# A change to a kernel

A Trainium2 kernel in Tile for eight cores. Each change is traced through the code before it is run; then its result is given, and at the end why.

## The inputs

From the reference program:

~~~python
D_MODEL = 1024
BATCH = 1
SEQ = 256
DEPTH = 1
DEC_BATCH = 1
DEC_SEQ = 512
PAST_LEN = 128
GRID_W = 64
D_MIX = D_MODEL
D_ATTN = D_MIX // 2
D_CONV = D_MIX - D_ATTN
HEAD_DIM = 64
N_HEADS = D_ATTN // HEAD_DIM
NA_ROWS_MAX = 8
NA_COLS = 16
CONV_WIDTH = 31
N_GROUPS = 4
EXPERTS_PER_GROUP = 8
N_EXPERTS = N_GROUPS * EXPERTS_PER_GROUP
TOP_K = 2
D_EXPERT = D_MODEL // 2
MOE_BLOCK = 128
EPS = 1e-6
D_IN = 3 * D_ATTN + 2 * D_CONV
kernel_name = 'hymba_natten_conformer_hmoe_encoder'
_drawn_inputs = setup_float32
def setup_float32(seed: int = 0) -> dict:
    key = jax.random.key(0)
    ks = jax.random.split(key, 24)
    f32 = jnp.float32
    nrm = lambda k, s, sc: jax.random.normal(k, s, f32) * sc
    return {
        'x_prompt': nrm(ks[0], (BATCH, SEQ, D_MODEL), 1.0),
        'x_sample': nrm(ks[1], (DEC_BATCH, DEC_SEQ, D_MODEL), 1.0),
        'norm1_g': 1.0 + nrm(ks[2], (DEPTH, D_MODEL), 0.02),
        'w_in': nrm(ks[3], (DEPTH, D_MODEL, D_IN), D_MODEL ** -0.5),
        'rpb': nrm(ks[4], (DEPTH, N_HEADS, 2 * NA_ROWS_MAX - 1, 2 * NA_COLS - 1), 0.1),
        'attn_out_g': 1.0 + nrm(ks[5], (DEPTH, D_ATTN), 0.02),
        'conv_w': nrm(ks[6], (DEPTH, CONV_WIDTH, D_CONV), CONV_WIDTH ** -0.5),
        'conv_b': nrm(ks[7], (DEPTH, D_CONV), 0.02),
        'conv_ln_g': 1.0 + nrm(ks[8], (DEPTH, D_CONV), 0.02),
        'conv_ln_b': nrm(ks[9], (DEPTH, D_CONV), 0.02),
        'conv_out_g': 1.0 + nrm(ks[10], (DEPTH, D_CONV), 0.02),
        'w_out': nrm(ks[11], (DEPTH, D_MIX, D_MODEL), D_MIX ** -0.5),
        'norm2_g': 1.0 + nrm(ks[12], (DEPTH, D_MODEL), 0.02),
        'w_group': nrm(ks[13], (DEPTH, D_MODEL, N_GROUPS), D_MODEL ** -0.5),
        'b_group': nrm(ks[14], (DEPTH, N_GROUPS), 0.01),
        'w_expert': nrm(ks[15], (DEPTH, N_GROUPS, D_MODEL, EXPERTS_PER_GROUP), D_MODEL ** -0.5),
        'b_expert': nrm(ks[16], (DEPTH, N_GROUPS, EXPERTS_PER_GROUP), 0.01),
        'w_e_gate': nrm(ks[17], (DEPTH, N_EXPERTS, D_MODEL, D_EXPERT), D_MODEL ** -0.5),
        'w_e_up': nrm(ks[18], (DEPTH, N_EXPERTS, D_MODEL, D_EXPERT), D_MODEL ** -0.5),
        'w_e_down': nrm(ks[19], (DEPTH, N_EXPERTS, D_EXPERT, D_MODEL), D_EXPERT ** -0.5),
        'final_g': 1.0 + nrm(ks[20], (D_MODEL,), 0.02),
    }
def setup_float32(seed=0):
    import zlib
    import numpy as np
    out = dict(_drawn_inputs(seed))
    spreads = {}
    factors = {'conv_ln_g': 2.76,
     'conv_out_g': 2.671,
     'b_group': 15.766,
     'b_expert': 15.764,
     'final_g': 8.711,
     'attn_out_g': 4.898,
     'conv_ln_b': 5.516,
     'norm2_g': 3.916}
    for name, (base, spread) in spreads.items():
        noise = np.random.default_rng([zlib.crc32(name.encode()), seed]).standard_normal(out[name].shape)
        drawn = base * np.exp(spread * noise) if base else spread * noise
        out[name] = __import__('jax').numpy.asarray(drawn.astype(out[name].dtype))
    for name, factor in factors.items():
        out[name] = (out[name] * factor).astype(out[name].dtype)
    return out
def setup_inputs():
    return {k: jnp.asarray(v).astype(jnp.bfloat16) for k, v in setup_float32(0).items()}
~~~

## The kernel

This version passes the check below. Parts that the changes do not touch are left out, as marked.

~~~python
from contextlib import ExitStack
import numpy as np
import concourse.bass as bass
import concourse.tile as tile
from concourse import mybir
from concourse.replica_groups import PhysicalAddress, get_dma_mask_from_physical, logical_to_physical_core_id
F32 = mybir.dt.float32
F16 = mybir.dt.float16
BF = mybir.dt.bfloat16
I32 = mybir.dt.int32
U32 = mybir.dt.uint32
ALU = mybir.AluOpType
AF = mybir.ActivationFunctionType
AX = mybir.AxisListType
GROUPS = [list(range(8))]
EPS = 1e-6
NEG = -60000.0
CAP = 128
BIG = 1024.0
def input_shard_spec():
    c8 = ("core_a", "core_b", "hbm")
    return {
        "rpb": (None, c8, None, None),
        "conv_w": (None, None, c8),
        "conv_b": (None, c8),
    }
def _consts():
# ... lines 28 to 32 left out
    pp[127 - ((i // 8) % 4 * 32 + i // 32 * 8 + i % 8), i] = 1.0
    masks = []
    for t in (0, 1, 3):
        col = 16 * t + 15 - (i % 16)
        cs = np.clip(col - 8, 0, 48)[:, None]
        key = (16 * t - 8 + np.arange(32))[None, :]
        masks.append(np.where((key >= cs) & (key < cs + 16), 0.0, NEG))
    for t in range(2):
        col = 32 * t + 31 - (i % 32)
        cs = np.clip(col - 8, 0, 48)[:, None]
        key = (32 * t - 8 + np.arange(48))[None, :]
        masks.append(np.where((key >= cs) & (key < cs + 16), 0.0, NEG))
    iota = np.broadcast_to(1.0 + i[None, :], (128, 128))
    tok = ((i // 16) * 96 + i % 16)[:, None] + 16 * np.arange(6)[None, :]
    parts = [
        ("ident", eye), ("idst", np.tile(np.eye(64), (2, 1))), ("perm_s", ps), ("perm_p", pp),
        ("ms0", masks[0]), ("ms1", masks[1]), ("ms2", masks[2]), ("mp0", masks[3]), ("mp1", masks[4]),
        ("iota", iota), ("tri", (i[:, None] <= i[None, :]).astype(float)), ("ones", np.ones((128, 128))),
        ("tok", tok - BIG), ("blk", np.tile(np.eye(16), (8, 1))), ("ord", np.broadcast_to(3.0 - np.arange(4), (128, 4))),
# ... lines 52 to 57 left out
def kernel(tc, ins, outs):
    nc = tc.nc
    V, S, T, G, Y = nc.vector, nc.scalar, nc.tensor, nc.gpsimd, nc.sync
    x_s, x_p = ins["x_sample"][0], ins["x_prompt"][0]
    out_p, out_s = outs[0][0], outs[1][0]
    cnp, coff = _consts()
    ctx = ExitStack()
# ... lines 65 to 67 left out
    dp = ctx.enter_context(tc.tile_pool(name="dram", bufs=1, space=bass.MemoryType.DRAM))
# ... lines 69 to 72 left out
    cst = kp.tile([128, cnp.shape[1]], F16, name="cst")
    def C(n):
        return cst[:, coff[n][0]:coff[n][0] + coff[n][1]]
    ident, iota, ones16 = C("ident"), C("iota"), C("ones")
    ybuf = wk.tile([128, 1024], F32, name="ybuf")
    hbuf = wk.tile([128, 1024], BF, name="hbuf")
    y, hb = ybuf[0:96], hbuf[0:96]
    xt = [ybuf[:, 512 * i:512 * i + 512].bitcast(BF) for i in range(2)] + [p1.tile([128, 1024], BF, name=f"x{i}") for i in range(2, 6)]
    wraw = p1.tile([128, 8, 5, 64], BF, name="wraw")
    wv = ins["w_in"][0].rearrange("(k p) (s c) -> p k s c", p=128, s=5)
    def load_x(i):
        if i < 4:
            src = x_s.rearrange("(r i c) f -> i r c f", r=8, i=4)[i]
        else:
            src = x_p.rearrange("(r i c) f -> i r c f", r=4, i=2)[i - 4]
        Y.dma_start(out=xt[i][:], in_=src)
    def load_w(s):
        Y.dma_start(out=wraw[:, :, s, :], in_=wv[:, :, s, bass.ds(pid_y * 64, 64)])
    rp = p1.tile([15, 80], BF, name="rp")
    V.memset(rp[:], 0.0)
    pk = p1.tile([48, 128], BF, name="pk")
    V.memset(pk[:], 0.0)
    pk1 = p1.tile([8, 128], BF, name="pk1")
    cwv = ins["conv_w"][0]
    load_x(0)
    S.dma_start(out=pk1[:], in_=ins["norm1_g"][0].rearrange("(k p) -> k p", p=128))
    G.dma_start(out=rp[:, 24:55], in_=ins["rpb"][0][0])
    S.dma_start(out=cst[:, 0:192], in_=cst_d[:, 0:192])
# ... lines 101 to 103 left out
    G.dma_start(out=pk[8:24, 0:64], in_=cwv[0:31:2, :])
    G.dma_start(out=pk[8:23, 64:128], in_=cwv[1:31:2, :])
    G.dma_start(out=pk[24:28, :], in_=ins["conv_out_g"][0].rearrange("(k p) -> k p", p=128))
    G.dma_start(out=pk[28:32, :], in_=ins["attn_out_g"][0].rearrange("(k p) -> k p", p=128))
# ... lines 108 to 114 left out
    scr_s = dp.tile([15, 16, 32], BF, name="scr_s")
    scr_p = dp.tile([7, 32, 48], BF, name="scr_p")
    G.dma_start(out=scr_s[:], in_=bass.AP(rp[:].tensor, rp[:].offset + 16, [list(rp[:].ap[0]), [1, 16], [1, 32]]))
    rq = rp[4:11, :]
    G.dma_start(out=scr_p[:], in_=bass.AP(rq.tensor, rq.offset, [list(rq.ap[0]), [1, 32], [1, 48]]))
    Y.dma_start(out=cst[:, 192:], in_=cst_d[:, 192:])
    bs = p1.tile([128, 8, 32], BF, name="bs")
    bp = p1.tile([128, 4, 48], BF, name="bp")
    sa = scr_s[:]
    Y.dma_start(out=bs[:], in_=bass.AP(sa.tensor, sa.offset, [[32, 128], [512, 8], [1, 32]]))
    sa = scr_p[:]
    Y.dma_start(out=bp[:], in_=bass.AP(sa.tensor, sa.offset, [[48, 128], [1536, 4], [1, 48]]))
    cb = wk.tile([128, 64], BF, name="cb")
    Y.dma_start(out=cb[:], in_=ins["conv_b"][:, :].to_broadcast([128, 64]))
    g2k = wk.tile([128, 8], BF, name="g2k")
    wrb = wk.tile([128, 288], BF, name="wrb")
    xo = wk.tile([96, 1024], BF, name="xo")
    lng = wk.tile([96, 512], BF, name="lng")
    lnb = wk.tile([96, 512], BF, name="lnb")
    fg = wk.tile([96, 1024], BF, name="fg")
    g2r = wk.tile([96, 1024], BF, name="g2r")
    rb = wk.tile([96, 36], BF, name="rb")
    Y.dma_start(out=lng[:], in_=ins["conv_ln_g"][:, :].to_broadcast([96, 512]))
    Y.dma_start(out=lnb[:], in_=ins["conv_ln_b"][:, :].to_broadcast([96, 512]))
    Y.dma_start(out=xo[0:64], in_=x_s.rearrange("(t s) f -> t s f", t=4)[:, bass.ds(pid_y * 16, 16), :])
    Y.dma_start(out=xo[64:96], in_=x_p.rearrange("(t s) f -> t s f", t=2)[:, bass.ds(pid_y * 16, 16), :])
    def late_params():
        Y.dma_start(out=g2k[:], in_=ins["norm2_g"][0].rearrange("(p k) -> p k", k=8))
        Y.dma_start(out=wrb[:, 0:32], in_=ins["w_group"][0].rearrange("(p k) g -> p (k g)", k=8))
        Y.dma_start(out=wrb[:, 32:288].rearrange("p (g x) -> p g x", g=4),
                    in_=ins["w_expert"][0].rearrange("g (p k) e -> p g (k e)", k=8))
        Y.dma_start(out=rb[:, 0:4], in_=ins["b_group"][:, :].to_broadcast([96, 4]))
        Y.dma_start(out=rb[:, 4:36], in_=ins["b_expert"][:, :, :].rearrange("l g e -> l (g e)").to_broadcast([96, 32]))
        Y.dma_start(out=g2r[:], in_=ins["norm2_g"][:, :].to_broadcast([96, 1024]))
        Y.dma_start(out=fg[:], in_=ins["final_g"][:].unsqueeze(0).to_broadcast([96, 1024]))
    hist = []
    def wload(out, in_, hold=None):
        d = Y.dma_start(out=out, in_=in_)
        if hold is not None:
            tc.add_manual_dep(d.ins, hold.ins.name,
                              mybir.DependencyInfo(mybir.DependencyClass.Sync, mybir.DependencyReason.DATA), reason="hold")
        if len(hist) >= 4:
            tc.add_manual_dep(d.ins, hist[-4].ins.name,
                              mybir.DependencyInfo(mybir.DependencyClass.Sync, mybir.DependencyReason.DATA), reason="pace")
        hist.append(d)
    wo_r = wk.tile([128, 8, 1024], BF, name="wo_r")
# ... lines 161 to 165 left out
    zero = wk.tile([128, 1024], BF, name="zero")
    V.memset(zero[:], 0.0)
    accD = dp.tile([768, 1024], BF, name="accD")
    wgA = kp.tile([128, 4, 8, 512], BF, name="wgA")
    wuA = kp.tile([128, 4, 8, 512], BF, name="wuA")
    wdA = kp.tile([128, 4, 4, 1024], BF, name="wdA")
    def expert(g, hold=None, part=slice(0, 3)):
        e = bass.ds(pid_y + 8 * g, 1)
        for a, key, kk in ((wgA[:, g], "w_e_gate", 8), (wuA[:, g], "w_e_up", 8), (wdA[:, g], "w_e_down", 4))[part]:
            src = ins[key][0][e].rearrange("e (k p) f -> p (e k) f", p=128)
            for h in range(4):
                wload(a[:, kk // 4 * h:kk // 4 * (h + 1), :], src[:, kk // 4 * h:kk // 4 * (h + 1), :], hold)
# ... lines 178 to 180 left out
    mhalf = kp.tile([128, 1], F32, name="mhalf")
    G.memset(mhalf[:], -0.5)
    onesb = kp.tile([128, 1], F16, name="onesb")
    G.memset(onesb[:], 1.0)
    zz = p1.tile([128, 832], F16, name="zz")
    G.memset(zz[:], 0.0)
    warm = p1.tile([128, 512], BF, name="warm")
    V.memset(warm[:], 0.0)
    ident32 = kp.tile([128, 128], F32, name="ident32")
    identb = kp.tile([128, 128], BF, name="identb")
    HD = kp.tile([128, 6, 1024], BF, name="HD")
    def after(a, b):
        tc.add_manual_dep(a.ins, b.ins.name,
                          mybir.DependencyInfo(mybir.DependencyClass.NoSync, mybir.DependencyReason.DATA), reason="order")
    sumT = kp.tile([128, 6, 96], BF, name="sumT")
    junkw = kp.tile([128, 1], F32, name="junkw")
    def rpow(dst, mean, pool, tag, n=96):
        t = pool.tile([n, 1], F32, name=f"rp{tag}", bufs=2)
        G.tensor_scalar(t[:], mean, EPS, None, ALU.add)
        G.tensor_tensor(dst, t[:], mhalf[0:n], ALU.pow)
    ET = mybir.EngineType
    order = ExitStack()
    order.enter_context(tc.manual_schedule(engines={ET.PE, ET.Activation, ET.DVE, ET.Pool}))
    hT = p1.tile([128, 8, 768], F16, name="hT")
    wf = wraw[:].bitcast(F16)
    send_a = wk.tile([64, 8, 96], F16, name="send_a")
    send_c = wk.tile([128, 6, 64], F16, name="send_c")
    ra8 = wk.tile([64, 8, 96], F16, name="ra8")
    rc = wk.tile([96, 8, 64], F16, name="rc")
    psx = ExitStack()
    ps = psx.enter_context(tc.psum_pool(name="ps1", bufs=1))
    if True:
        wps = ps.tile([128, 512], F32, name="pc", bufs=1)
# ... lines 214 to 216 left out
        g1t = kp.tile([128, 8], F32, name="g1t")
        def g1_cols():
            V.tensor_copy(identb[:], ident)
            gkp = ps.tile([128, 8], BF, name="tp", bufs=2)
            T.transpose(gkp[:], pk1[:], identb[0:8, 0:8])
            V.tensor_copy(g1t[:], gkp[:])
        def fold(s, e):
            e.tensor_tensor(wf[:, :, s], wraw[:, :, s], g1t[:].unsqueeze(2).to_broadcast([128, 8, 64]), ALU.mult)
        xns = {}
        def norm_a(i):
            ss = p1.tile([128, 1], F32, name="ss", bufs=3)
            S.activation(hbuf[:], xt[i][:], AF.Square, scale=1.0 / 32, accum_out=ss[:])
            rs = p1.tile([128, 1], F32, name="rs", bufs=3)
            rpow(rs[:], ss[:], p1, "x", 128)
            xns[i] = rs
        def norm_b(i):
            xn = p1.tile([128, 1024], F16, name="xn", bufs=2)
            V.tensor_scalar(xn[:], xt[i][:], xns[i][:], None, ALU.mult)
            tp = ps.tile([128, 8, 128], F16, name="tp", bufs=2)
            for k in range(8):
                T.transpose(tp[:, k, :].rearrange("p (a r c) -> p r a c", r=8 if i < 4 else 4, c=8),
                            xn[:, 128 * k:128 * k + 128], ident)
            xns[i] = tp
        def busy(n):
            for _ in range(n):
                T.matmul(wps[:], warm[:, 0:128], warm[:], start=True, stop=True)
        def norm_c(i):
            (S.copy if i >= 3 else V.tensor_copy)(hT[:, :, 128 * i:128 * i + 128], xns[i][:])
        qT = p1.tile([64, 768], F16, name="qT")
        kT = p1.tile([64, 768], F16, name="kT")
        def proj_qk(j):
            pq = ps.tile([128, 512], F32, name="ot" if j == 2 else "mm", bufs=2 if j == 2 else 3)
            for k in range(8):
                T.matmul(pq[:, 0:256], wf[:, k, 0:2, :], hT[:, k, 256 * j:256 * j + 256], start=(k == 0), stop=(k == 7))
            return pq
        def proj_z(j, pq):
            o, n = 256 * j, 256
            pz = ps.tile([128, 512], F32, name="mm", bufs=3)
            na = 4 if j < 2 else 8
            nr = 8 if j < 2 else 4
            for k in range(8):
                T.matmul(pz[:, 0:n], wf[:, k, 3:5, :], hT[:, k, o:o + n].rearrange("p (a r c) -> p r a c", a=na, c=8),
                         start=(k == 0), stop=(k == 7))
            return o, n, na, nr, pq, pz
        def proj_out(j, st):
# ... lines 262 to 264 left out
            th = p1.tile([64, 256], F32, name="th", bufs=2)
            S.activation(th[:], pz[64:128, 0:n], AF.Tanh, scale=0.5)
            w = 8 * na
            for half, d in ((0, 15), (64, 14)):
                zo = d + (32 * j if j < 2 else 544)
                dst = zz[half:half + 64, zo:zo + 64 * (nr - 1) + w]
                dst = bass.AP(dst.tensor, dst.offset, [list(dst.ap[0]), [64, nr], [1, w]])
                V.scalar_tensor_tensor(dst, th[:].rearrange("p (r c) -> p r c", r=nr), 1.0,
                                       pz[0:64, 0:n].rearrange("p (r c) -> p r c", r=nr), ALU.add, ALU.mult)
        pv = ps.tile([128, 8, 64], F32, name="ot", bufs=2)
        vt = p1.tile([128, 8, 64], F16, name="vt")
        blocks = {}
        spec = [("s", 8, 24), ("s", 24, 40), ("s", 40, 56), ("s", 0, 8), ("s", 56, 64), ("p", 24, 40), ("p", 0, 24), ("p", 40, 64)]
        def vproj(bs_):
            for b in bs_:
                w, c0, c1 = spec[b]
                nr = 8 if w == "s" else 4
                m = nr * (c1 - c0)
                o = (0 if w == "s" else 512) + nr * c0
                blocks[(w, c0, c1)] = (b, m)
                for k in range(8):
                    T.matmul(pv[0:m, b, :], hT[:, k, o:o + m], wf[:, k, 2, :], start=(k == 0), stop=(k == 7))
# ... lines 287 to 309 left out
        pkp = ps.tile([128, 48], BF, name="ot", bufs=2)
        T.transpose(pkp[:], pk[:], identb[0:48, 0:48])
        pkt = kp.tile([128, 48], F32, name="pkt")
# ... lines 313 to 325 left out
        cwh = p1.tile([128, 16], F16, name="cwh")
        G.tensor_scalar(cwh[:], pkt[:, 8:24], 0.5, None, ALU.mult)
        dg = p1.tile([128, 16, 64], F16, name="dg")
# ... lines 329 to 331 left out
        for n in range(3):
            t = p1.tile([128, 8, 32], F16, name=f"bms{n}")
            G.tensor_tensor(t[:], bs[:], C(f"ms{n}").unsqueeze(1).to_broadcast([128, 8, 32]), ALU.add)
            bm_s.append(t)
        for n in range(2):
            t = p1.tile([128, 4, 48], F16, name=f"bmp{n}")
# ... lines 338 to 342 left out
        pc = ps.tile([128, 6, 64], F32, name="pc", bufs=1)
        def conv(t):
            o = 128 * t if t < 4 else 544 + 128 * (t - 4)
            for i in range(16):
                T.matmul(pc[:, t, :], zz[:, o + 2 * i:o + 2 * i + 128], dg[:, i, :], start=(i == 0), stop=(i == 15))
        def conv_send():
            V.tensor_tensor(send_c[:], pc[:], cb[:].unsqueeze(1).to_broadcast([128, 6, 64]), ALU.add)
            with tc.collective(replica_groups=GROUPS, shared_outs=[rc[:]], sems=1) as cc:
                n2 = cc.remote_dma_broadcast_einops(rc[:], send_c[:], remote_sem=cc.sems[0],
                                                    rearrange="R (S q) t f -> S (t q) R f", sizes={"q": 16, "t": 6})
                cc.wait_inc(cc.sems[0], n2, acquire=[rc[:]])
        cT = wk.tile([128, 4, 96], F16, name="cT")
        g8 = kp.tile([64, 8], F32, name="g8")
        def cv1():
            V.tensor_scalar(c1[:], c5[:], s_c[:], 0.5, ALU.mult, ALU.mult)
            ctp = ps.tile([128, 4, 96], F16, name="pc", bufs=1)
            for k in range(4):
                T.transpose(ctp[:, k, :], c1[:, 128 * k:128 * k + 128], ident[0:96, 0:96])
            V.tensor_tensor(cT[:], ctp[:], pkt[:, 24:28].unsqueeze(2).to_broadcast([128, 4, 96]), ALU.mult)
            V.tensor_copy(g8[:, 0:8:2], pkt[0:64, 28:32])
            V.tensor_copy(g8[:, 1:8:2], pkt[64:128, 28:32])
        def cv2():
            for h in range(2):
                hs = slice(512 * h, 512 * h + 512)
                pm = ps.tile([128, 512], F32, name="mm", bufs=3)
                for k in range(4):
                    T.matmul(pm[0:96], cT[:, k, :], wo[:, 4 + k, hs], start=(k == 0), stop=(k == 3))
                V.tensor_tensor(y[:, hs], pm[0:96], xo[:, hs], ALU.add)
# ... lines 371 to 379 left out
        def att1(job):
            w, i, q, kk, nr, base, bm, bl = job
            lo, hi = bl[0][1], bl[1][2]
            nk = hi - lo
            a0 = lo - base
            sc = ps.tile([128, nr * nk], F32, name="mm", bufs=3)
            T.matmul(sc[:], C("perm_" + w), bm[:, :, a0:a0 + nk].rearrange("p r (a c) -> p a r c", c=8), start=True, stop=False)
            T.matmul(sc[:], q, kk[:, nr * lo:nr * hi], start=False, stop=True)
            return sc
        def att1b(job, sc):
            w, i, q, kk, nr, base, bm, bl = job
            nk = bl[1][2] - bl[0][1]
            nm = p1.tile([128, 1], F32, name="nm", bufs=4)
            V.tensor_reduce(nm[:], sc[:], AX.X, ALU.max, negate=True)
            pp = p1.tile([128, nr * nk], F16, name=f"pp{w}{nk}", bufs=3)
            rsum = p1.tile([128, 1], F32, name="rsum", bufs=4)
            S.activation(pp[:], sc[:], AF.Exp, bias=nm[:], accum_out=rsum[:])
            return pp, rsum
        def att2(job, st):
# ... lines 399 to 402 left out
            rr = p1.tile([128, 1], F32, name="rr", bufs=2)
            V.reciprocal(rr[:], rsum[:])
            pn = p1.tile([128, nr * nk], F16, name=f"pn{w}{nk}", bufs=3)
            G.tensor_scalar(pn[:], pp[:], rr[:], None, ALU.mult)
            pt = ps.tile([128, 2, 128], F16, name="tp", bufs=2)
# ... lines 408 to 411 left out
        def att2b(job, pt):
            w, i, q, kk, nr, base, bm, bl = job
            ptb = p1.tile([128, 2, 128], F16, name="ptb", bufs=2)
            ot = ps.tile([64, 128], F32, name="ot", bufs=2)
            for n, key in enumerate(bl):
                b, m = blocks[key]
                S.copy(ptb[0:m, n, :], pt[0:m, n, :])
            return ptb, ot
        def att3(job, st):
            w, i, q, kk, nr, base, bm, bl = job
            ptb, ot = st
            for n, key in enumerate(bl):
                b, m = blocks[key]
                T.matmul(ot[:], vt[0:m, b, :], ptb[0:m, n, :].rearrange("p (a r c) -> p r a c", r=nr, c=8), start=(n == 0), stop=(n == 1))
            if w == "s":
                S.copy(sav[:, 0:4, :, i, :], ot[:].rearrange("p (t r q) -> p t r q", t=4, r=2))
            else:
                ov = ot[:].rearrange("p (t r c q) -> p t r c q", t=2, r=2, c=2)
                for r in range(2):
                    (V.tensor_copy if r else S.copy)(sav[:, 4:6, r, 2 * i:2 * i + 2, :], ov[:, :, r])
        vproj(range(5))
        proj_out(2, st2)
# ... lines 434 to 449 left out
        g2f = wk.tile([128, 8], F32, name="g2f")
        wr = wk.tile([128, 8, 36], F32, name="wr")
        def rfold():
            G.tensor_copy(g2f[:], g2k[:])
            G.tensor_tensor(wr[:, :, 0:4], wrb[:, 0:32].rearrange("p (k g) -> p k g", k=8),
                            g2f[:].unsqueeze(2).to_broadcast([128, 8, 4]), ALU.mult)
            for g in range(4):
                G.tensor_tensor(wr[:, :, 4 + 8 * g:12 + 8 * g], wrb[:, 32 + 64 * g:96 + 64 * g].rearrange("p (k e) -> p k e", k=8),
                                g2f[:].unsqueeze(2).to_broadcast([128, 8, 8]), ALU.mult)
# ... lines 459 to 461 left out
        st = lnp.tile([96, 6], F32, name="st")
        mv = lnp.tile([96, 2], F32, name="mv")
        rsd = lnp.tile([96, 1], F32, name="rsd")
        c1 = lnp.tile([96, 512], F16, name="c1")
        c4 = lnp.tile([96, 512], F16, name="c4")
        c5 = lnp.tile([96, 512], F16, name="c5")
        sc4 = lnp.tile([96, 1], F32, name="sc4")
        s_c = lnp.tile([96, 1], F32, name="s_c")
        def ln1():
            V.bn_stats(st[:], rcf)
            V.bn_aggr(mv[:], st[:])
            rpow(rsd[:], mv[:, 1:2], lnp, "c")
        def ln2a():
            V.tensor_scalar(c1[:], rcf, mv[:, 0:1], rsd[:], ALU.subtract, ALU.mult)
            V.tensor_tensor(c1[:], c1[:], lng[:], ALU.mult)
        def ln2b():
            V.tensor_tensor(c1[:], c1[:], lnb[:], ALU.add)
            S.activation(c4[:], c1[:], AF.Tanh, scale=0.5)
        def ln3a():
            V.scalar_tensor_tensor(c5[:], c4[:], 1.0, c1[:], ALU.add, ALU.mult)
        def ln3b():
            S.activation(c4[:], c5[:], AF.Square, scale=2048 ** -0.5, accum_out=sc4[:])
            rpow(s_c[:], sc4[:], lnp, "c")
        for i in range(2, 9):
# ... lines 486 to 504 left out
        cv2()
    with tc.collective(replica_groups=GROUPS, shared_outs=[ra8[:]], sems=1) as cc:
        n1 = cc.remote_dma_broadcast_einops(ra8[:], send_a[:], remote_sem=cc.sems[0], rearrange="R p S f -> S p R f")
        cc.wait_inc(cc.sems[0], n1, acquire=[ra8[:]])
    rfold()
    pst.close()
    p2 = pst.enter_context(tc.sbuf_pool(name="p2", bufs=1))
    info = wk.tile([96, 8, 4], F16, name="info")
    if True:
        wps = ps.tile([128, 512], F32, name="pc", bufs=1)
        def keep_warm(n):
            for _ in range(n):
                T.matmul(wps[:], identb[:], wo_b, start=True, stop=True)
        wo_b = zero[:, 0:512]
        keep_warm(4)
        rag = p2.tile([128, 4, 96], F16, name="rag")
        for n in range(2):
            V.tensor_tensor(rag[64 * n:64 * n + 64], ra8[:, n:8:2, :], g8[:, n:8:2].unsqueeze(2).to_broadcast([64, 4, 96]), ALU.mult)
        asq = p2.tile([128, 4, 96], F16, name="asq")
        for n in range(2):
            S.activation(asq[64 * n:64 * n + 64], ra8[:, n:8:2, :], AF.Square)
        pss = ps.tile([96, 1], F32, name="ot", bufs=2)
        s_a = p2.tile([96, 1], F32, name="s_a")
        mss = p2.tile([96, 1], F32, name="mss")
        yss = p2.tile([96, 2], F32, name="yss")
        yT = p2.tile([128, 8, 96], F32, name="yT")
        pms = []
        for h in range(2):
            hs = slice(512 * h, 512 * h + 512)
            pm = ps.tile([128, 512], F32, name="mm", bufs=3)[0:96]
# ... lines 535 to 542 left out
        yg = p2.tile([96, 1024], F32, name="yg")
        keep_warm(3)
        for h in range(2):
            hs = slice(512 * h, 512 * h + 512)
            V.scalar_tensor_tensor(y[:, hs], pms[h], s_a[:], y[:, hs], ALU.mult, ALU.add)
            jy = p2.tile([96, 512], F32, name="jy", bufs=1)
            S.activation(jy[:], y[:, hs], AF.Square, scale=1.0 / 32, accum_out=yss[:, h:h + 1])
        G.tensor_tensor(yg[:, 512:1024], y[:, 512:1024], g2r[:, 512:1024], ALU.mult)
        V.tensor_tensor(yg[:, 0:512], y[:, 0:512], g2r[:, 0:512], ALU.mult)
        r2 = wk.tile([96, 1], F32, name="r2")
        ysum = p2.tile([96, 1], F32, name="ysum")
        yps = []
        for h in range(2):
            yp = ps.tile([128, 4, 96], F32, name="tp", bufs=2)
# ... lines 557 to 562 left out
        S.copy(yT[:, 4:8, :], yps[1][:])
        S.activation(hb[:, 0:512], yg[:, 0:512], AF.Copy, scale=r2[:])
        S.activation(hb[:, 512:1024], yg[:, 512:1024], AF.Copy, scale=r2[:])
        keep_warm(2)
        pl = ps.tile([96, 36], F32, name="ot", bufs=2)
        for k in range(8):
            T.matmul(pl[:], yT[:, k, :], wr[:, k, :], start=(k == 0), stop=(k == 7))
        L = p2.tile([96, 36], F32, name="L")
        V.scalar_tensor_tensor(L[:], pl[:], r2[:], rb[:], ALU.mult, ALU.add)
    psx.close()
    ngm = p2.tile([96, 1], F32, name="ngm")
    V.tensor_reduce(ngm[:], L[:, 0:4], AX.X, ALU.max, negate=True)
    ge = p2.tile([96, 4], F32, name="ge")
    gs = p2.tile([96, 1], F32, name="gs")
    S.activation(ge[:], L[:, 0:4], AF.Exp, bias=ngm[:], accum_out=gs[:])
    pen = p2.tile([96, 4], F32, name="pen")
    V.tensor_scalar(pen[:], L[:, 0:4], ngm[:], 0.0, ALU.add, ALU.is_lt)
    em = p2.tile([96, 4, 8], F32, name="em")
# ... lines 581 to 583 left out
    rgs = p2.tile([96, 1], F32, name="rgs")
    V.reciprocal(rgs[:], gs[:])
    top = p2.tile([96, 8], F32, name="top")
    V.max(top[:], emf)
    nv1 = p2.tile([96, 1], F32, name="nv1")
    V.tensor_scalar(nv1[:], top[:, 0:1], -1.0, None, ALU.mult)
    ee = p2.tile([96, 32], F32, name="ee")
    S.activation(ee[:], emf, AF.Exp, bias=nv1[:])
    gsel = p2.tile([96, 32], F32, name="gsel")
    den = p2.tile([96, 1], F32, name="den")
    V.scalar_tensor_tensor(gsel[:], emf, top[:, 1:2], ee[:], ALU.is_ge, ALU.mult, accum_out=den[:])
    rden = p2.tile([96, 1], F32, name="rden")
# ... lines 596 to 604 left out
    rt = wk.tile([128, 6, 4], F16, name="rt")
    with tc.collective(replica_groups=GROUPS, shared_outs=[HD[:], rt[:]], sems=3) as cc:
        n1 = cc.remote_dma_broadcast_einops(HD[:, :, 0:512], hb[:, 0:512], remote_sem=cc.sems[0], repeat="R (t q) f -> S (R q) t f", sizes={"q": 16, "t": 6})
        n2 = cc.remote_dma_broadcast_einops(rt[:], info[:], remote_sem=cc.sems[1], rearrange="R (t q) S f -> S (R q) t f", sizes={"q": 16, "t": 6})
        n3 = cc.remote_dma_broadcast_einops(HD[:, :, 512:1024], hb[:, 512:1024], remote_sem=cc.sems[2], repeat="R (t q) f -> S (R q) t f", sizes={"q": 16, "t": 6})
        cc.wait_inc(cc.sems[1], n2, acquire=[rt[:]])
        cc.wait_inc(cc.sems[0], n1, acquire=[HD[:, :, 0:512]])
        cc.wait_inc(cc.sems[2], n3, acquire=[HD[:, :, 512:1024]])
    pst.close()
    p4 = pst.enter_context(tc.sbuf_pool(name="p4", bufs=1))
    rcv = [p4.tile([128, 2, 1024], BF, name=f"rcv{n}") for n in range(3)]
    oall = wo_r[0:96]
    yhl = p4.tile([96, 2, 1024], BF, name="yhl")
    comb = ExitStack()
    cc = comb.enter_context(tc.collective(replica_groups=GROUPS, shared_outs=[r[:] for r in rcv], sems=3))
    p3s = ExitStack()
    p3 = p3s.enter_context(tc.sbuf_pool(name="p3", bufs=1))
    m16 = p3.tile([128, 6, 4], F16, name="m16")
    V.tensor_scalar(m16[:], rt[:], 0.0, None, ALU.is_gt)
    posm = p3.tile([128, 6, 4], F16, name="posm")
    cnt = p3.tile([128, 4], F32, name="cnt")
    ti = p3.tile([128, 6, 4, 2], F16, name="ti")
    V.tensor_copy(ti[:, :, :, 0], C("tok").unsqueeze(2).to_broadcast([128, 6, 4]))
    V.tensor_copy(ti[:, :, :, 1], rt[:])
    def pick_slots(pos, e=None):
        sel = p3.tile([128, 6, CAP], BF, name="sel", bufs=5)
        (e or V).tensor_tensor(sel[:], iota.unsqueeze(1).to_broadcast([128, 6, CAP]), pos.unsqueeze(2).to_broadcast([128, 6, CAP]), ALU.is_equal)
        return sel
    def slot_info(pi, sel, info_cols):
        for t in range(6):
            T.matmul(pi, sel[:, t, :], info_cols(t), start=(t == 0), stop=(t == 5))
    def slot_ids(pi):
        idx = p3.tile([128, 1], U32, name="idx", bufs=5)
        V.tensor_scalar(idx[:], pi[:, 0:1], BIG, None, ALU.add)
        gate = p3.tile([128, 1], F32, name="gate", bufs=5)
        V.tensor_copy(gate[:], pi[:, 1:2])
        return idx, gate
    def collect(sel, xp, n=None):
        for k in range(8):
            for t in range(6):
                a, b = xp[k // 4][:, k % 4, :], sel[:, t, :]
                if n is not None:
                    a, b = a.shape_from_register(n), b.shape_from_register(n)
                T.matmul(a, HD[:, t, 128 * k:128 * k + 128], b, start=(t == 0), stop=(t == 5))
    def keep(xp):
        xg = p3.tile([128, 8, 128], BF, name="xg", bufs=3)
        V.tensor_copy(xg[:, 0:4], xp[0][:])
        S.copy(xg[:, 4:8], xp[1][:])
        return xg
    def down(ps, hid, w, idx, gate):
        yb = p3.tile([128, 1024], BF, name="yb", bufs=2)
        for h in range(2):
            py = ps.tile([128, 512], F32, name="py", bufs=3)
            for f in range(4):
                T.matmul(py[:], hid[:, f, :], w(f, h), start=(f == 0), stop=(f == 3))
            if h:
                S.activation(yb[:, 512:1024], py[:], AF.Copy, scale=gate[:])
            else:
                V.tensor_scalar(yb[:, 0:512], py[:], gate[:], None, ALU.mult)
        G.indirect_dma_start(accD[:], bass.IndirectOffsetOnAxis(ap=idx[:], axis=0), yb[:], None,
                             bounds_check=767, oob_is_err=False)
    def gate_up(g, xg, acc, n=None):
        pg, pu = acc
        for dst, w in ((pg, wgA), (pu, wuA)):
            for f in range(4):
                for k in range(8):
                    a, b = dst[:, f, :], xg[:, k, :]
                    if n is not None:
                        a, b = a.shape_from_register(n), b.shape_from_register(n)
                    T.matmul(a, w[:, g, k, 128 * f:128 * f + 128], b, start=(k == 0), stop=(k == 7))
    def hidden(acc):
        pg, pu = acc
        sg = p3.tile([128, 4, 128], F32, name="sgl", bufs=2)
        S.activation(sg[:], pg[:], AF.Silu)
        hid = p3.tile([128, 4, 128], BF, name="hid", bufs=3)
        V.tensor_tensor(hid[:], sg[:], pu[:], ALU.mult)
        return hid
    def down_of(ps, g, hid, idx, gate):
        down(ps, hid, lambda f, h: wdA[:, g, f, 512 * h:512 * h + 512], idx, gate)
    key = p3.tile([128, 4], F32, name="key")
    kmx = p3.tile([128, 1], F32, name="kmx")
    oh = p3.tile([128, 4], F32, name="oh")
    xs = p3.tile([128, 3], F32, name="xs")
    jk = p3.tile([128, 4], F32, name="jk")
    pos5 = p3.tile([128, 6], F16, name="pos5")
    pos5f = p3.tile([128, 6], F32, name="pos5f")
    ti5 = p3.tile([128, 6, 2], F16, name="ti5")
    gt5 = p3.tile([128, 6], F32, name="gt5")
    def fullest():
        V.scalar_tensor_tensor(key[:], cnt[:], 4.0, C("ord"), ALU.mult, ALU.add)
        V.tensor_reduce(kmx[:], key[:], AX.X, ALU.max)
        V.tensor_scalar(oh[:], key[:], kmx[:], None, ALU.is_equal)
    def which():
        V.scalar_tensor_tensor(jk[:], oh[:], 1.0, C("ord"), ALU.mult, ALU.mult, accum_out=xs[:, 1:2])
        V.tensor_scalar(xs[:, 1:2], xs[:, 1:2], -1.0, 3.0, ALU.mult, ALU.add)
    def overflow_slots():
        ohb = oh[:].unsqueeze(1).to_broadcast([128, 6, 4])
        pick = p3.tile([128, 6, 4], F32, name="pick", bufs=2)
        V.tensor_tensor(pick[:], posm[:], ohb, ALU.mult)
        V.tensor_reduce(pos5f[:], pick[:], AX.X, ALU.add)
        V.tensor_scalar(pos5[:], pos5f[:], -float(CAP), None, ALU.add)
        sl = pick_slots(pos5[:])
        pick2 = p3.tile([128, 6, 4], F32, name="pick", bufs=2)
        V.tensor_tensor(pick2[:], rt[:], ohb, ALU.mult)
        V.tensor_reduce(gt5[:], pick2[:], AX.X, ALU.add)
        V.tensor_copy(ti5[:, :, 0], C("tok"))
        V.tensor_copy(ti5[:, :, 1], gt5[:])
        return sl
    def overflow_tile(ps, xg5, xp, acc, gs_, idx, gate):
        hid = p3.tile([128, 4, 128], BF, name="hid", bufs=3)
        pg, pu = [b[:].rearrange("p f n -> p (f n)") for b in acc]
        sg = p3.tile([128, 4, 128], F32, name="sgl", bufs=2)
        sgf = sg[:].rearrange("p f n -> p (f n)")
        hx = p3.tile([128, 512], BF, name="hx")
        for k in range(8):
            T.matmul(pg, xg5[:, k, :], wgA[:, bass.ds(gs_, 1), k, :].squeeze(1), start=(k == 0), stop=(k == 7))
        S.activation(sgf, pg, AF.Silu)
        up = [pu[:, 0:256], xp[0][:].rearrange("p f n -> p (f n)")[:, 0:256]]
        for h in range(2):
            for k in range(8):
                T.matmul(up[h], xg5[:, k, :], wuA[:, bass.ds(gs_, 1), k, 256 * h:256 * h + 256].squeeze(1), start=(k == 0), stop=(k == 7))
        hp = ps.tile([128, 512], F32, name="py", bufs=3)
        hpb = hp[:].bitcast(BF).rearrange("p (k n) -> p k n", k=8)
        for h in range(2):
            V.tensor_tensor(hx[:, 256 * h:256 * h + 256], sgf[:, 256 * h:256 * h + 256], up[h], ALU.mult)
            for f in (2 * h, 2 * h + 1):
                T.transpose(hpb[:, f, :], hx[:, 128 * f:128 * f + 128], identb[:])
            V.tensor_copy(hid[:, 2 * h:2 * h + 2], hpb[:, 2 * h:2 * h + 2])
        down(ps, hid, lambda f, h: wdA[:, bass.ds(gs_, 1), f, 512 * h:512 * h + 512].squeeze(1), idx, gate)
    order.enter_context(tc.manual_schedule(engines={ET.PE, ET.Activation, ET.DVE, ET.Pool}))
    PEONLY = [mybir.EngineType.PE]
    sr = [T.shape_register(g) for g in range(5)]
    ci = p3.tile([1, 4], I32, name="ci")
    xi = p3.tile([1, 8], I32, name="xi")
    with tc.psum_pool(name="ps3", bufs=1) as ps:
        bank = []
        for name in ("xpa", "xpb", "pg0", "pu0"):
            b = ps.tile([128, 4, 128], F32, name=name)
            bank.append(b)
            for _ in range(2):
                T.matmul(b[:].rearrange("p f n -> p (f n)"), zero[:, 0:128], zero[:, 0:512], start=True, stop=True)
        xp, acc = bank[0:2], bank[2:4]
        sm = ps.tile([128, 64], F32, name="sm", bufs=1)
        pcn = sm[:, 0:4]
        pp_ = sm[:, 4:28].rearrange("p (t g) -> p t g", t=6)
        pis = [sm[:, 40 + 2 * g:42 + 2 * g] for g in range(5)]
        for t in range(6):
            T.matmul(pcn, ones16, m16[:, t, :], start=(t == 0), stop=(t == 5))
        V.tensor_scalar(ci[:], pcn[0:1], 1.0, float(CAP), ALU.max, ALU.min)
        T.matmul(pp_, C("tri"), m16[:], start=True, stop=False, skip_group_check=True)
        for t in range(5):
            T.matmul(pp_[:, t + 1:6, :], ones16, m16[:, t, :].unsqueeze(1).to_broadcast([128, 5 - t, 4]),
                     start=False, stop=(t == 4), skip_group_check=True)
        V.tensor_tensor(posm[:], pp_, m16[:], ALU.mult)
        sel = [pick_slots(posm[:, :, 0])]
        _, ns = nc.values_load_multi_w_load_instructions(
            ci[0:1, :], engines=PEONLY, min_val=1, max_val=CAP, skip_runtime_bounds_check_because="clamped to 1..CAP just above")
        T.move_shape([sr[0]], [[(1, ns[0])]])
        collect(sel[0], xp, sr[0])
        for g in range(1, 4):
            T.move_shape([sr[g]], [[(1, ns[g])]])
        sel.append(pick_slots(posm[:, :, 1]))
        xgs = {0: keep(xp)}
        sel.append(pick_slots(posm[:, :, 2]))
        sel.append(pick_slots(posm[:, :, 3]))
        V.tensor_copy(cnt[:], pcn)
        fullest()
        hids, routes = {}, {}
        for g in range(4):
            gate_up(g, xgs[g], acc, sr[g])
            slot_info(pis[g], sel[g], lambda t, g=g: ti[:, t, g, :])
            if g < 3:
                collect(sel[g + 1], xp, sr[g + 1])
            hids[g] = hidden(acc)
            if g < 3:
                xgs[g + 1] = keep(xp)
            routes[g] = slot_ids(pis[g])
            if g == 0:
                G.memset(oall.rearrange("p a b -> p (a b)").bitcast(F32), 0.0)
                sel.append(overflow_slots())
                rnd = p3.tile([128, 4], F32, name="rnd")
                V.tensor_scalar(rnd[:], cnt[:], float(CAP), None, ALU.is_gt)
                for j in range(2, 6):
                    V.scalar_tensor_tensor(rnd[:], cnt[:], float(CAP * j), rnd[:], ALU.is_gt, ALU.add)
                V.tensor_reduce(xs[:, 0:1], rnd[:], AX.X, ALU.add)
                which()
                V.tensor_reduce(xs[:, 2:3], cnt[:], AX.X, ALU.max)
                V.tensor_scalar(xs[:, 2:3], xs[:, 2:3], -float(CAP), 1.0, ALU.add, ALU.max)
                V.tensor_scalar(xs[:, 2:3], xs[:, 2:3], float(CAP), None, ALU.min)
                V.tensor_copy(xi[:, 4:7], xs[0:1, :])
                V.tensor_scalar(xi[:, 7:8], xs[0:1, 0:1], -1.0, 0.0, ALU.add, ALU.max)
            if g == 2:
                slot_info(pis[4], sel[4], lambda t: ti5[:, t, :])
                routes[4] = slot_ids(pis[4])
            if g in (1, 2):
                down_of(ps, g - 1, hids[g - 1], *routes[g - 1])
            if g == 1:
                V.tensor_copy(yhl[:, 0], y[:])
                V.tensor_tensor(yhl[:, 1], y[:], yhl[:, 0], ALU.subtract)
            if g == 2:
                n5 = nc.values_load(xi[0:1, 6:7], engines=PEONLY, min_val=1, max_val=CAP)
                T.move_shape([sr[4]], [[(1, n5)]])
                gs_ = nc.values_load(xi[0:1, 5:6], engines=PEONLY, min_val=0, max_val=3)
        collect(sel[4], xp, sr[4])
        xg5 = keep(xp)
        down_of(ps, 2, hids[2], *routes[2])
        down_of(ps, 3, hids[3], *routes[3])
        order.close()
        over = nc.values_load(xi[0:1, 4:5], min_val=0, max_val=20)
        with tc.If(over > 0):
            order.enter_context(tc.manual_schedule(engines={ET.PE, ET.Activation, ET.DVE, ET.Pool}))
            overflow_tile(ps, xg5, xp, acc, gs_, *routes[4])
            order.close()
    with tc.If(over > 1):
        more = nc.values_load(xi[0:1, 7:8], min_val=0, max_val=20)
        with tc.For_i(0, more):
            V.scalar_tensor_tensor(cnt[:], oh[:], -float(CAP), cnt[:], ALU.mult, ALU.add)
            V.scalar_tensor_tensor(posm[:], oh[:].unsqueeze(1).to_broadcast([128, 6, 4]), -float(CAP), posm[:], ALU.mult, ALU.add)
            fullest()
            sl = overflow_slots()
            which()
            V.tensor_copy(xi[:, 5:6], xs[0:1, 1:2])
            gr = nc.values_load(xi[0:1, 5:6], engines=PEONLY, min_val=0, max_val=3)
            with tc.psum_pool(name="ps4", bufs=1) as ps:
                pi = ps.tile([128, 2], F32, name="sm", bufs=1)
                slot_info(pi[:], sl, lambda t: ti5[:, t, :])
                ids = slot_ids(pi[:])
                b = [ps.tile([128, 4, 128], F32, name=f"pg{n}") for n in range(4)]
                collect(sl, b[0:2])
                overflow_tile(ps, keep(b[0:2]), b[0:2], b[2:4], gr, *ids)
    p3s.close()
    av = accD[:].rearrange("(s n x) f -> n s x f", s=8, n=3)
    ns = [cc.remote_dma_broadcast_einops(rcv[n][:], av[n], remote_sem=cc.sems[n],
                                         rearrange="R S (t q) f -> S (R q) t f", sizes={"q": 16}) for n in range(3)]
    for n in range(3):
        cc.wait_inc(cc.sems[n], ns[n], acquire=[rcv[n][:]])
    comb.close()
    p5 = pst.enter_context(tc.sbuf_pool(name="p5", bufs=1))
    fin = tc.collective(replica_groups=GROUPS, shared_outs=[oall], sems=3)
    order.enter_context(tc.manual_schedule(engines={ET.PE, ET.Activation, ET.DVE, ET.Pool}))
    with tc.psum_pool(name="ps5", bufs=1) as ps, fin as cc:
        pzs = [[ps.tile([96, 512], F32, name=f"pz{n}{h}") for h in range(2)] for n in range(3)]
        rows3 = [slice(32 * n, 32 * n + 32) for n in range(3)]
        hs2 = [slice(0, 512), slice(512, 1024)]
        for n in range(3):
            for h in range(2):
                for m in range(2):
                    T.matmul(pzs[n][h][rows3[n]], identb[0:96, rows3[n]], yhl[:, m, hs2[h]], start=(m == 0), stop=False)
        for n in range(3):
            for h in range(2):
                for t in range(2):
                    T.matmul(pzs[n][h][rows3[n]], sumT[:, 2 * n + t, rows3[n]], rcv[n][:, t, hs2[h]], start=False, stop=(t == 1))
        outs3 = [p5.tile([96, 1024], BF, name=f"o{n}")[rows3[n]] for n in range(3)]
        zss = [p5.tile([96, 2], F32, name=f"zss{n}")[rows3[n]] for n in range(3)]
        zm, r3 = [[p5.tile([96, 1], F32, name=f"{nm}{n}")[rows3[n]] for n in range(3)] for nm in ("zm", "r3")]
        zr = [p5.tile([96, 512], F32, name=f"zr{n}")[rows3[n]] for n in range(3)]
        def squares(n):
            for h in range(2):
                jz = p5.tile([96, 512], BF, name="jz", bufs=2)[rows3[n]]
                S.activation(jz, pzs[n][h][rows3[n]], AF.Square, scale=1.0 / 32, accum_out=zss[n][:, h:h + 1])
        def rstd(n):
            V.tensor_scalar(zm[n], zss[n][:, 0:1], zss[n][:, 1:2], EPS, ALU.add, ALU.add)
            G.tensor_tensor(r3[n], zm[n], mhalf[rows3[n]], ALU.pow)
        def scale_v(n, h):
            V.scalar_tensor_tensor(outs3[n][:, hs2[h]], pzs[n][h][rows3[n]], r3[n], fg[rows3[n], hs2[h]], ALU.mult, ALU.mult)
        def scale_a(n):
            S.activation(zr[n], pzs[n][1][rows3[n]], AF.Copy, scale=r3[n])
            G.tensor_tensor(outs3[n][:, 512:1024], zr[n], fg[rows3[n], 512:1024], ALU.mult)
        def send_rows(n):
            rows, o = rows3[n], outs3[n]
            for arm in tc.SwitchCoreId([ET.Pool]):
                me, node = arm.logical % 8, arm.pa.node_id
                first = arm.logical - me
                phys = [logical_to_physical_core_id(first + r, node, trn_type="TRN2") for r in range(8)]
                masks = [get_dma_mask_from_physical(p, phys[0]) for p in phys]
                to = PhysicalAddress.from_phys(phys[0])
                if me == 0:
                    if n == 0:
                        cc.wait_entry_barrier(synchronizes=[oall])
                    cc.wait_inc(cc.sems[n], sum(m_.bit_count() for m_ in masks[1:]), acquire=[oall[rows]])
                else:
                    cc.remote_dma(oall[rows, me, :], o, remote_sem=cc.sems[n], pid=to.pnc,
                                  routing_id=to.rid, dma_engine_mask=masks[me])
        squares(0)
        rstd(0)
        squares(1)
        squares(2)
        scale_v(0, 0)
        rstd(1)
        scale_v(0, 1)
        send_rows(0)
        scale_v(1, 0)
        rstd(2)
        scale_a(1)
        send_rows(1)
        scale_v(2, 0)
        scale_a(2)
        send_rows(2)
        order.close()
    for t in range(6):
        dst = (out_s if t < 4 else out_p)[128 * (t % 4):128 * (t % 4) + 128, :].rearrange("(r q) f -> q r f", r=8)
        e = S if t == 5 else Y
        e.dma_start(out=dst[:, 0, :], in_=outs3[t // 2][16 * (t % 2):16 * (t % 2) + 16])
        e.dma_start(out=dst[:, 1:8, :], in_=oall[16 * t:16 * t + 16, 1:8])
    pst.close()
    ctx.close()
~~~

## The check

Each version is built for the chip and then run in the instruction-level simulator with its race detector on. The run must end, and the outputs must be finite and agree with the reference within bounds. A version can fail by a data race, a semaphore race, a deadlock, NaN or inf, wrong values, a read of memory that it has not written, or a refusal by the build. The simulator fills memory that was never written with NaN and refuses most reads of bytes that still belong to an earlier tile. Tile gives a tile its slot at its first write; tiles of one tag take their slots in the order in which the code first writes them, while other ready work may be reordered; a deadlock over slots is found when the kernel is built.

## Change 1, to the kernel above

~~~diff
--- before.py
+++ after.py
@@ -857,7 +857,6 @@
         outs3 = [p5.tile([96, 1024], BF, name=f"o{n}")[rows3[n]] for n in range(3)]
         zss = [p5.tile([96, 2], F32, name=f"zss{n}")[rows3[n]] for n in range(3)]
         zm, r3 = [[p5.tile([96, 1], F32, name=f"{nm}{n}")[rows3[n]] for n in range(3)] for nm in ("zm", "r3")]
-        zr = [p5.tile([96, 512], F32, name=f"zr{n}")[rows3[n]] for n in range(3)]
         def squares(n):
             for h in range(2):
                 jz = p5.tile([96, 512], BF, name="jz", bufs=2)[rows3[n]]
@@ -867,9 +866,6 @@
             G.tensor_tensor(r3[n], zm[n], mhalf[rows3[n]], ALU.pow)
         def scale_v(n, h):
             V.scalar_tensor_tensor(outs3[n][:, hs2[h]], pzs[n][h][rows3[n]], r3[n], fg[rows3[n], hs2[h]], ALU.mult, ALU.mult)
-        def scale_a(n):
-            S.activation(zr[n], pzs[n][1][rows3[n]], AF.Copy, scale=r3[n])
-            G.tensor_tensor(outs3[n][:, 512:1024], zr[n], fg[rows3[n], 512:1024], ALU.mult)
         def send_rows(n):
             rows, o = rows3[n], outs3[n]
             for arm in tc.SwitchCoreId([ET.Pool]):
@@ -895,16 +891,16 @@
         send_rows(0)
         scale_v(1, 0)
         rstd(2)
-        scale_a(1)
+        scale_v(1, 1)
         send_rows(1)
         scale_v(2, 0)
-        scale_a(2)
+        scale_v(2, 1)
         send_rows(2)
         order.close()
-    for t in range(6):
-        dst = (out_s if t < 4 else out_p)[128 * (t % 4):128 * (t % 4) + 128, :].rearrange("(r q) f -> q r f", r=8)
-        e = S if t == 5 else Y
-        e.dma_start(out=dst[:, 0, :], in_=outs3[t // 2][16 * (t % 2):16 * (t % 2) + 16])
-        e.dma_start(out=dst[:, 1:8, :], in_=oall[16 * t:16 * t + 16, 1:8])
+    for n in range(3):
+        dst = (out_s if n < 2 else out_p)[256 * (n % 2):256 * (n % 2) + 256, :].rearrange("(t r q) f -> t q r f", t=2, r=8)
+        Y.dma_start(out=dst[:, :, 0, :], in_=outs3[n].rearrange("(t q) f -> t q f", t=2))
+        for t in range(2):
+            Y.dma_start(out=dst[t][:, 1:8, :], in_=oall[32 * n + 16 * t:32 * n + 16 * t + 16, 1:8])
     pst.close()
     ctx.close()
~~~

### Trace

1. The diff, in order.
- The three `zr` tiles in pool `p5` go (name `zr{n}`, [96, 512] F32, 2048 bytes per partition each).
- `scale_a` goes: one ScalarE copy from `pzs[n][1]` to `zr`, and one Pool multiply into `outs3[n][:, 512:1024]`.
- `scale_a(1)` and `scale_a(2)` become `scale_v(1, 1)` and `scale_v(2, 1)`: VectorE, bank `pzs[n][1]`, `r3[n]`, `fg`, `outs3[n]`.
- The store loop runs over n in 0..2 instead of t in 0..5. It stores `outs3[n]` in one DMA through `rearrange("(t q) f -> t q f", t=2)`, and `oall` in two DMAs of 16 rows. All stores are issued from `Y`; before, those of t = 5 came from `S`.

2. Is a removed name still used? `zr` appears only in its allocation and in `scale_a`. `scale_a` is called only at the two replaced lines. All of this region is printed, and no use is left. Space in `p5` shrinks by 6144 bytes per partition.

3. Are the operands of `scale_v(1, 1)` legal? The instruction reads `pzs[1][1][32:64]` (F32, PSUM), the scalar `r3[1]` (F32, SBUF, [32, 1]) and `fg[32:64, 512:1024]` (BF, SBUF), and writes `outs3[1][:, 512:1024]` (BF, SBUF). The Trainium skill's PSUM page lets a VectorE instruction take at most one tensor input from PSUM, and this one has one. All operands start at partition 32. For n = 2 they start at 64. The widths are 512 on both sides.

4. Does the arithmetic stay the same? `scale_a` formed `pzs * r3` in `zr`, then multiplied by `fg`. `scale_v` does both with `ALU.mult, ALU.mult` in one instruction, with F32 inside and one rounding to BF. Columns 512:1024 of `outs3[1]` and `outs3[2]` are each written once, by `scale_v(n, 1)`, and columns 0:512 by `scale_v(n, 0)`. All 1024 columns of the 32 rows are thus written before `send_rows(n)`.

5. PSUM banks: [96, 512] F32 is 2 KiB, so the six `pz` tiles each fill one bank of eight. Can VectorE's read of `pzs[1][1]` meet ScalarE's square read of that bank? `squares(1)` reads it and feeds `zss[1]`. `rstd(1)` reads `zss[1][:, 1:2]` and forms `zm[1]`; Pool forms `r3[1]`; `scale_v(1, 1)` needs `r3[1]`. That data chain puts the read after the square is complete. For `pzs[2][1]` the chain `squares(2)`, `rstd(2)`, `r3[2]`, `scale_v(2, 1)` does the same. The matmuls into either bank precede the squares by data.

6. Engine order after the change.
- VectorE: zm0, scale(0,0), zm1, scale(0,1), scale(1,0), zm2, scale(1,1), scale(2,0), scale(2,1).
- Pool: r3_0, r3_1, send 0, r3_2, send 1, send 2.
- ScalarE: only the six squares.

Can core 0's Pool block everything? On core 0, send 0 waits for the entry barrier and `cc.sems[0]`. That semaphore is raised by cores 1 to 7, whose send 0 needs scale(0,0) and scale(0,1). Those need r3_0 and squares(0), which are ahead of the send everywhere. Core 0's r3_2 comes after that wait, and scale(2, ...) after r3_2. No other core needs core 0's r3_2. Send 1 on another core needs scale(1,1), which follows zm2 on VectorE; zm2 needs `zss[2]` only, so no cycle arises. The removed Pool multiplies carried data, and with them went only the waits between ScalarE, Pool and `zr`.

7. Do the remote semaphores change? `send_rows`, its masks and `sum(m_.bit_count() for m_ in masks[1:])` are untouched. The source `o = outs3[n]` now has VectorE as its only writer, and the remote DMA issued from Pool reads it after that write as a tile dependency.

8. The destinations of the stores. For n = 0, `out_s[0:256]` splits as t = 2, r = 8, q = 16, which is 256 rows. Row t·128 + r·16 + q is the old `128 * t + 16 r + q`. For n = 1 the base is 256, the old t = 2, 3. For n = 2 the target is `out_p` with `256 * (2 % 2)` = 0, the old t = 4, 5 at rows 0 and 128. `dst[:, :, 0, :]` is [2, 16, 1024] and `dst[t][:, 1:8, :]` is [16, 7, 1024]. The two are disjoint in r and cover all 768 rows.

9. The `oall` sources: 32n + 16t gives 0, 16, 32, 48, 64, 80, equal to the old `16 * t`. The shape is [16, 7, 1024], with partitions in dim 0. On core 0 each is written by the remote sends ending in `cc.wait_inc(..., acquire=[oall[rows]])`. On the other cores `G.memset(oall...` has written it. No byte is unwritten.

10. The new SBUF access is `outs3[n].rearrange("(t q) f -> t q f", t=2)`. As written it has t stepping 16 partitions (2 trips), q stepping one partition (16 trips) and f contiguous. The skill's DMA page warns that a non-leading dim that steps whole partitions mis-addresses, because the partition comes from dim 0. Does that fire here? The walk is t = 0, q = 0..15 on partitions 32n to 32n+15, then t = 1 on the next 16. Since the t step is exactly 16 q steps, the two dims name one uniform run of 32 partitions in order. This differs from the page's `(k p) f -> p k f`, whose order is permuted. It collapses without loss to one dim-0 run of 32. If it is carried uncollapsed, q = 1 would run on past the `o0` row into neighbouring bytes of the same partition, such as an unwritten row of another `o` tile.

11. Is there evidence on how the two sides are matched? The store's other side is [131072, 2], [1024, 16], [1, 1024], which cannot collapse. The printed load `Y.dma_start(out=xo[0:64], in_=x_s.rearrange("(t s) f -> t s f", t=4)[...])` pairs a flat 64-partition SBUF side with a DRAM side split 4 by 16. One DMA of a contiguous partition run against such a split pattern is therefore accepted. Whether the builder folds the explicit split back is not printed, so this point stays open. The order of elements is right under every reading that follows the pattern's own indices.

12. Does moving every store to `Y` matter? The destinations are disjoint, and no store reads what another writes. Each waits on its own producers. Completion order between them is not relied upon.

13. Weighing. VectorE scaling, banks, Pool order, row mapping and `oall` all close. The riskiest new access is the `(t q)` split of `outs3[n]`. Its two partition dims form one contiguous run, and `outs3 = [...][rows3[n]]` bounds it to 32 written rows. The remaining risk is the literal pattern reaching the queues, which would read unwritten or foreign bytes. The forecast is a pass, with that one reservation.

Verdict before the run: it passes the check (chance of passing: 66 in 100).

### Result

The version read memory that it had not written, or went out of bounds.

~~~text
concourse.bass_interp.WorkerFailure: Worker process crashed during simulation: 1 (exit code 1), 2 (exit code 1), 3 (exit code 1), 4 (exit code 1), 5 (exit code 1), 7 (exit code 1), 8 (exit code 1)
Worker 1 raised ValueError: o0_2060: access pattern [[16384, 2], [1, 16384]] at element offset 0, with 2-byte elements, spans bytes [0, 32768) of each partition, counted from the tensor's first byte there, but the tensor's bytes there are [0, 2048). On trn2 a run past the end does not wrap into the next partition: it lands on whatever is allocated after the tensor in the same one. Keep the access inside the tensor, or allocate one tensor that covers the whole range
(The other workers' errors are in this exception's `raised`, and on stderr.)
~~~

## Trying a fix

Step 10 names the fault: the uncollapsed split of `outs3[n]`. For `o0_2060`, [16384, 2] is 16 rows of 1024 elements; [1, 16384] joins q and f, 32768 bytes against 2048. Rows must stay in dim 0; the plain slice keeps one DMA, paired as the `xo` load is.

~~~diff
--- before.py
+++ after.py
@@ -900,5 +900,5 @@
     for n in range(3):
         dst = (out_s if n < 2 else out_p)[256 * (n % 2):256 * (n % 2) + 256, :].rearrange("(t r q) f -> t q r f", t=2, r=8)
-        Y.dma_start(out=dst[:, :, 0, :], in_=outs3[n].rearrange("(t q) f -> t q f", t=2))
+        Y.dma_start(out=dst[:, :, 0, :], in_=outs3[n])
         for t in range(2):
             Y.dma_start(out=dst[t][:, 1:8, :], in_=oall[32 * n + 16 * t:32 * n + 16 * t + 16, 1:8])
~~~

The source becomes 32 partitions of 1024 elements, 2048 bytes each, inside its tile. In order they match t, q and f of the destination, 32768 elements on both sides. The risk is that a store is refused where the shapes are [32, 1024] and [2, 16, 1024]; the passing `xo` load pairs [64, 1024] with [4, 16, 1024], though with the split on the source. The `oall` stores keep their dim 0 and their `t` loop. Chance of passing: 86 in 100.

The patched version passed the check.

The run confirms that a flat [32, 1024] SBUF source is accepted against the [2, 16, 1024] destination, and that the outputs agree with the reference; the patched version was not run on a chip. The patch cures the fault: `outs3[n]` steps partitions in dim 0 alone. It adds no order and gives up no part of the change, since the own rows still leave in one DMA for each n. No other printed store splits an SBUF partition axis.

## Why change 1 failed

What decides the case is that only dim 0 of an SBUF operand selects partitions, and every later dim is a step inside the partition. The Trainium skill's DMA page (rules for kernel authors) states it, and the message reports its consequence: the joined q and f run past the tensor's row in the same partition. Before the change, `outs3[t // 2][16 * (t % 2):16 * (t % 2) + 16]` sliced the partitions and left them in dim 0.

A chip would be harmed: by that page such a pattern builds, runs and mis-addresses, reading whatever lies after the tensor. That is not run here.

The trace in hindsight. Step 10 asked the right question and closed it wrongly. It cited the rule on later dims that step whole partitions, then assumed that the split "collapses without loss to one dim-0 run of 32". The rule exempts no such order; its printed exception is a destination walked through a DGE shape register. The step's own uncollapsed reading, q = 1 running past the `o0` row, is what the message reports.

Step 11 said that the DRAM side `[131072, 2], [1024, 16], [1, 1024]` "cannot collapse". Its last two dims can: 1024 elements of step 1 meet the step of 1024. The step's last sentence is false too: with q taken as a step inside the partition, as the message takes it, every element from q = 1 on is the wrong one. Its evidence, `xo[0:64]`, keeps the SBUF side flat and splits only DRAM. That supports the flat source of the patched version, which passed, and not a split of the SBUF side.

Step 13 repeats step 10's error: the slice `[rows3[n]]` does not bound the access to "32 written rows", since the rearranged pattern leaves the row inside its partition.

Step 6 let core 0's Pool wait at `cc.wait_inc`. That call only declares the count and holds no engine; the step's conclusion that no cycle arises stands.

To carry over. When a change splits the partition axis of an SBUF operand with a rearrange, write out its [step, count] pairs: only dim 0 may step partitions, even if the split would fold back to one run. The exception is a DMA destination walked through a DGE shape register.
